# A change to a kernel

A Trainium2 kernel in Tile for eight cores. Each change is traced through the code before it is run; then its result is given, and at the end why.

## The inputs

From the reference program:

~~~python
D_MODEL = 1024
BATCH = 1
SEQ = 2048
DEPTH = 2
CHUNK = 64
TM_HEAD = 64
TM_WIDTH = D_MODEL // 2
TM_HEADS = TM_WIDTH // TM_HEAD
TM_DECAY_RANK = 64
TM_AICL_RANK = 64
TM_LN_EPS = 64e-5
SC_WIDTH = D_MODEL // 2
SC_KERNEL = 3
CF_WIDTH = D_MODEL // 2
CF_KERNEL = 31
SSD_HEAD = 64
SSD_WIDTH = D_MODEL // 2
SSD_HEADS = SSD_WIDTH // SSD_HEAD
SSD_STATE = 128
SSD_GROUPS = 2
SSD_HPG = SSD_HEADS // SSD_GROUPS
SSD_CONV = 4
SSD_XBC = SSD_WIDTH + 2 * SSD_GROUPS * SSD_STATE
TM_COLS = 4 * TM_WIDTH + TM_DECAY_RANK + TM_AICL_RANK
SC_COLS = 4 * SC_WIDTH
EVEN_COLS = TM_COLS + SC_COLS
CF_COLS = 3 * CF_WIDTH
SSD_COLS = SSD_WIDTH + SSD_XBC + SSD_HEADS
ODD_COLS = CF_COLS + SSD_COLS
NORM_EPS = 1e-6
kernel_name = "hybrid_rwkv7_shortconv_conformer_ssd_trunk"
_first_inputs = setup_float32
_narrow_inputs = setup_float32
~~~

The reference program's inputs, by name, type and shape, before any split over the cores:

~~~text
x: bfloat16 [1, 2048, 1024]
c: bfloat16 [1, 1024]
ada_w: bfloat16 [2, 1024, 3072]
ada_b: bfloat16 [2, 3072]
norm_pre: bfloat16 [2, 1024]
norm_post: bfloat16 [2, 1024]
ev_w_in: bfloat16 [1, 1024, 4224]
ev_w_out: bfloat16 [1, 1024, 1024]
tm_mu: bfloat16 [1, 2176]
tm_w0: bfloat16 [1, 512]
tm_w2: bfloat16 [1, 64, 512]
tm_a0: bfloat16 [1, 512]
tm_a2: bfloat16 [1, 64, 512]
tm_k_k: bfloat16 [1, 8, 64]
tm_k_a: bfloat16 [1, 8, 64]
tm_r_k: bfloat16 [1, 8, 64]
tm_lnx_g: bfloat16 [1, 512]
tm_lnx_b: bfloat16 [1, 512]
sc_conv_w: bfloat16 [1, 3, 512]
od_w_in: bfloat16 [1, 1024, 3080]
od_w_out: bfloat16 [1, 1024, 1024]
cf_conv_w: bfloat16 [1, 31, 512]
cf_conv_b: bfloat16 [1, 512]
cf_ln_g: bfloat16 [1, 512]
cf_ln_b: bfloat16 [1, 512]
ssd_conv_w: bfloat16 [1, 4, 1024]
ssd_conv_b: bfloat16 [1, 1024]
ssd_dt_bias: bfloat16 [1, 8]
ssd_a_log: bfloat16 [1, 8]
ssd_d: bfloat16 [1, 8]
ssd_norm_g: bfloat16 [1, 512]
~~~

## The kernel

This version passes the check below. Parts that the changes do not touch are left out, as marked.

~~~python
import math
import ml_dtypes
import numpy as np
import concourse.bass as bass
from concourse import mybir
from concourse.replica_groups import get_cc_xor_peer_info
BF = mybir.dt.bfloat16
F32 = mybir.dt.float32
ACTF = mybir.ActivationFunctionType
ALU = mybir.AluOpType
GROUPS = [list(range(8))]
ALL = ("core_a", "core_b", "hbm")
def input_shard_spec():
    return {
        "ada_w": (None, None, ALL),
        "ada_b": (None, ALL),
    }
def _consts():
    b = {}
    p = np.arange(128)
    blk = p // 64
    same = blk[:, None] == blk[None, :]
# ... lines 23 to 31 left out
        lm = ((r // (2 * s)) == (c // (2 * s))) & ((r // s) % 2 == 1) & ((c // s) % 2 == 0)
# ... lines 33 to 86 left out
def kernel(tc, ins, outs):
    nc = tc.nc
    ins = {k: (v[:, :] if len(v.shape) == 2 else v[:, :, :]) for k, v in ins.items()}
    V, A, P, G, S = nc.vector, nc.scalar, nc.tensor, nc.gpsimd, nc.sync
    mult, add, sub = ALU.mult, ALU.add, ALU.subtract
# ... lines 92 to 94 left out
    CLOG = 0.5 * math.exp(-0.5)
    from contextlib import ExitStack
    es = ExitStack()
    with es:
        const = es.enter_context(tc.sbuf_pool(name="const", bufs=1))
        wpool = es.enter_context(tc.sbuf_pool(name="wpool", bufs=4))
        psum = es.enter_context(tc.psum_pool(name="psum", bufs=8))
        rot = es.enter_context(tc.sbuf_pool(name="rot", bufs=2))
        def last_on(e):
            return next(i for i in reversed(nc.cur_bb.bb.instructions) if i.engine == e)
        ET = mybir.EngineType
        L0 = ExitStack()
        l0 = L0.enter_context(tc.sbuf_pool(name="l0", bufs=1))
        LB = ExitStack()
        lb = LB.enter_context(tc.sbuf_pool(name="lb", bufs=1))
        es.enter_context(tc.manual_schedule(engines={mybir.EngineType.SP}))
        def ps(shape, dt=F32):
            return psum.tile(shape, dt, name="ps", tag="b", bufs=6)
        def psf(shape, dt=F32):
            return psum.tile(shape, dt, name="psf", tag="f", bufs=2)
        adaw = []
        crow = const.tile([8, 128], BF, name="crow")
        S.dma_start(out=crow[:], in_=ins["c"][0].rearrange("(t p) -> t p", p=128))
        NB = arr.shape[1] - 128
        identt = const.tile([128, 128], BF, name="identt")
        A.dma_start(out=identt[:], in_=cb_d[:, NB:])
        vr1 = const.tile([64, 128], BF, name="vr1")
        vr2 = const.tile([128, 128], BF, name="vr2")
        vr4 = const.tile([96, 128], BF, name="vr4")
# ... lines 124 to 128 left out
        def vload(eng, t, key, ap, n):
            eng.dma_start(out=(vr4 if t else vr1)[vo[t] : vo[t] + n, :], in_=ap)
            voff[key] = (t, vo[t])
            vo[t] += n
        def row128(ap):
            return ap.rearrange("(t p) -> t p", p=128)
        def hd128(nm):
            return ins[nm][0].rearrange("(t a) d -> t (a d)", a=2)
# ... lines 137 to 141 left out
        adab = const.tile([1, 768], BF, name="adab")
        A.dma_start(out=adab[:], in_=ins["ada_b"].rearrange("l f -> (l f)").unsqueeze(0))
        def load_ada(l):
            t = wpool.tile([128, 8, 512], BF, name="w", tag="w")
            adaw.append(t)
            S.dma_start(
                out=t[:, :, 0:384], in_=ins["ada_w"][l].rearrange("(k p) f -> p k f", p=128)
            )
# ... lines 150 to 152 left out
        x = l0.tile([128, 2, 1024], BF, name="x")
        xh = lb.tile([2, 1024], BF, name="xh")
# ... lines 155 to 160 left out
        cb = const.tile([128, NB], BF, name="cb")
        cf = const.tile([128, farr.shape[1]], F32, name="cf")
        def C(k):
            if k == "ident":
                return identt[:]
            o, n = off[k]
            return cb[:, o : o + n]
        def CF(k):
            o, n = foff[k]
            return cf[:, o : o + n]
        ident = C("ident")
        A.dma_start(out=cf[:], in_=cf_d[:])
        w2a = const.tile([65, 512], BF, name="w2a")
        a2t = const.tile([128, 512], BF, name="a2t")
        G.dma_start(out=w2a[0:64, :], in_=ins["tm_w2"][0])
        G.dma_start(out=w2a[64:65, :], in_=ins["tm_w0"])
        G.dma_start(out=a2t[64:128, :], in_=ins["tm_a2"][0])
        def wload(src, c0, n):
            t = wpool.tile([128, 8, 512], BF, name="w", tag="w")
            S.dma_start(
                out=t[:, :, 0:n], in_=src[:, c0 : c0 + n].rearrange("(k p) f -> p k f", p=128)
            )
            return t
        ev = ins["ev_w_in"][0]
        wd_t = const.tile([128, 8, 128], BF, name="wd_t")
# ... lines 186 to 189 left out
        nfm = const.tile([128, 1], F32, name="nfm")
        o_nf = foff["nf"][0]
        V.tensor_copy(nfm[:], cf[:, bass.ds(pid_v + o_nf, 1)])
        ltm = const.tile([128, 2, 8], F32, name="ltm")
        V.tensor_copy(ltm[:, 0], cf[:, bass.ds(pid_v * 8 + foff["lt"][0], 8)])
        V.tensor_scalar(ltm[:, 1], ltm[:, 0], -1.0, 1.0, mult, add)
        def transposes(dst_ps, pairs):
            for out_ap, in_ap, idn in pairs:
                P.transpose(out_ap, in_ap, idn)
        def rsqrt_small(out, in_, shape_p, n, scale, eps):
            t = rot.tile([128, 8], F32, name="rq", tag="rq")
            V.tensor_scalar(t[0:shape_p, 0:n], in_, scale, eps, mult, add)
            G.tensor_tensor(out, t[0:shape_p, 0:n], CF("mhalf")[0:shape_p, 0:n], ALU.pow)
        pt = ps([128, 8], BF)
        P.transpose(pt[:, :], crow[:], ident[0:8, 0:8])
        cth = const.tile([128, 8], F32, name="cth")
        A.activation(cth[:], pt[:], ACTF.Tanh, scale=0.5)
        ca = const.tile([128, 8], BF, name="ca")
        V.scalar_tensor_tensor(ca[:], cth[:], 1.0, pt[:], add, mult)
        every = [None, None]
        def ada(l):
            mrow = const.tile([1, 384], F32, name="mrow", tag="mrow")
            every[l] = const.tile([8, 384], F32, name="every%d" % l)
            pm = ps([128, 512])
            for k in range(8):
                P.matmul(
                    pm[0:1, 0:384], ca[:, k : k + 1], adaw[l][:, k, 0:384], start=k == 0, stop=k == 7
                )
            V.scalar_tensor_tensor(
                mrow[:],
                pm[0:1, 0:384],
                0.5,
                adab[:, l * 384 : (l + 1) * 384],
                mult,
                add,
            )
            with tc.collective(replica_groups=GROUPS, shared_outs=[every[l][:]], sems=1) as cc:
                (recv,) = cc.sems
                inc = cc.remote_dma_broadcast_einops(
                    every[l][:], mrow[:], remote_sem=recv, repeat="R p f -> S (R p) f"
                )
                cc.wait_inc(recv, inc, acquire=[every[l][:]])
        ada(0)
        gsc = const.tile([1, 8], F32, name="gsc")
        def gate(ap):
            S.dma_start(out=gsc[0:1, 0 : ap.shape[1]], in_=ap)
# ... lines 236 to 247 left out
        wv = wload(ev, 1024, 512)
# ... lines 249 to 253 left out
        h3 = const.tile([8, 3], BF, name="h3")
# ... lines 255 to 257 left out
        npost = l0.tile([128, 2, 1024], BF, name="npost")
# ... lines 259 to 267 left out
        def norm_rows(src, np_, dst, n):
            ss = rot.tile([128, 2], F32, name="ss", tag="ss")
            for a in range(n):
                junk = rot.tile([128, 1024], BF, name="junk", tag="junk", bufs=2)
# ... lines 272 to 274 left out
            rs = rot.tile([128, 2], F32, name="rs", tag="rs")
# ... lines 276 to 280 left out
        xr = lb.tile([128, 2, 1024], BF, name="xr", tag="xr")
        xhr = lb.tile([2, 1024], BF, name="xhr", tag="sq")
        norm_rows(x[:], 128, xr[:], 2)
        norm_rows(xh[:], 2, xhr[:], 1)
        vt1 = const.tile([128, 64], F32, name="vt1")
        pt = ps([128, 64], BF)
        P.transpose(pt[:], vr1[:], ident[0:64, 0:64])
        V.tensor_copy(vt1[:], pt[:])
        vt4 = const.tile([128, 96], F32, name="vt4")
        def vc(key, i, n=1):
            t, o = voff[key]
            return (vt4 if t else vt1)[:, o + i : o + i + n]
        omu = const.tile([128, 17], F32, name="omu")
        muh = const.tile([128, 17], F32, name="muh")
# ... lines 295 to 298 left out
        a0h = const.tile([128, 4], F32, name="a0h")
        V.tensor_scalar(a0h[:], vc("a0", 0, 4), 0.5, None, mult)
        kah = const.tile([128, 8], F32, name="kah")
        V.tensor_scalar(kah[:, 0:4], vc("ka", 0, 4), 0.5, None, mult)
        V.tensor_scalar(kah[:, 4:8], vc("ka", 0, 4), -0.5, 1.0, mult, add)
        modT = const.tile([128, 2, 24], F32, name="modT")
        Gm = const.tile([128, 2, 8], F32, name="Gm")
        def make_mod(l):
            pt = ps([128, 3, 8])
            for j in range(3):
                P.transpose(pt[:, j, :], every[l][:, j * 128 : (j + 1) * 128], CF("id8")[0:8, :])
            V.tensor_copy(modT[:, l].rearrange("p (r j) -> p j r", j=3), pt[:])
            V.scalar_tensor_tensor(
                Gm[:, l], modT[:, l, 8:16], 1.0, vc("npre", l * 8, 8), add, mult
            )
        make_mod(0)
        gp = const.tile([128, 2, 1024], BF, name="gp")
        def make_gp(l):
            for R, c0, n, d0 in ((5, 128, 256, 0), (6, 0, 384, 256), (7, 0, 384, 640)):
                pg = psf([128, 512])
                P.matmul(
                    pg[:, 0:n],
                    ident[0:8, R : R + 1].broadcast_to([8, 128]),
                    evb[l][:, c0 : c0 + n],
                    start=True,
                    stop=True,
                )
                gc = rot.tile([128, 384], BF, name="gc", tag="gc")
                A.activation(gc[:, 0:n], pg[:, 0:n], ACTF.Copy, scale=32.0)
                G.tensor_tensor(gp[:, l, d0 : d0 + n], gc[:, 0:n], npost[:, l, d0 : d0 + n], mult)
# ... lines 329 to 351 left out
        def halo_T(xr, n, hT, l):
            pt = ps([128, 8, 32], BF)
            for k in range(8):
                P.transpose(pt[:, k, 0:n], xr[0:n, k * 128 : (k + 1) * 128], ident[0:n, 0:n])
            t = rot.tile([128, 8, 32], F32, name="ht", tag="ht", bufs=1)
            V.tensor_tensor(
                t[:, :, 0:n], pt[:, :, 0:n], Gm[:, l].unsqueeze(2).broadcast_to([128, 8, n]), mult
            )
            V.tensor_tensor(
                t[:, :, 0:n], t[:, :, 0:n], modT[:, l, 0:8].unsqueeze(2).broadcast_to([128, 8, n]), add
            )
            V.tensor_scalar(hT[:, :, 0:n], t[:, :, 0:n], nfm[:], None, mult)
        hT = l0.tile([128, 8, 258], BF, name="hT")
        to_T(xr, hT, 2, 0)
        halo_T(xhr, 2, hT, 0)
        def proj(w, c, hT, c0, n, m=128, pf=None):
            p = (pf or ps)([128, 512])
            for k in range(8):
                P.matmul(
                    p[0:m, 0:n], w[:, k, c : c + m], hT[:, k, c0 : c0 + n], start=k == 0, stop=k == 7
                )
            return p
        def tshift(w, c, dst, j, pf=None):
            p = proj(w, c, hT, 0, 258, pf=pf)
            t = rot.tile([128, 256], F32, name="tsh", tag="tsh" if pf is None else "tshf")
            A.activation(t[:], p[:, 1:257], ACTF.Copy, scale=muh[:, j : j + 1])
            V.scalar_tensor_tensor(dst, p[:, 2:258], omu[:, j : j + 1], t[:], mult, add)
        wdad = lb.tile([128, 256], BF, name="wdad")
        tshift(wd_t, 0, wdad[:], 16)
        twd = lb.tile([65, 256], BF, name="twd")
        V.memset(twd[64:65, :], 1.0)
        A.activation(twd[0:64, :], wdad[0:64, :], ACTF.Tanh)
        kt = lb.tile([128, 4, 256], BF, name="kt")
        rt = l0.tile([128, 4, 256], BF, name="rt")
        vt = l0.tile([128, 4, 256], BF, name="vt")
        gt = l0.tile([128, 4, 256], BF, name="gt")
        half = lambda t, a: t[:, :, a * 128 : (a + 1) * 128]
        def head_stat(sqt, scale, eps, op0, op1):
            pss = ps([128, 8])
            for i in range(4):
                P.matmul(pss[:], sqt(i), C("sel")[:, i * 8 : (i + 1) * 8], start=i == 0, stop=i == 3)
            st = rot.tile([128, 8], F32, name="st", tag="hst")
            V.tensor_scalar(st[:], pss[:], scale, eps, op0, op1)
            rs = rot.tile([128, 8], BF, name="rsh", tag="rsh")
            G.tensor_tensor(rs[:], st[:], CF("mhalf")[:, 0:8], ALU.pow)
            return rs
        def head_bcast(rs):
            pb = ps([128, 4, 128])
            for i in range(4):
                for e in range(2):
                    P.matmul(
                        pb[e * 64 : e * 64 + 64, i],
                        rs[:, 2 * i + e : 2 * i + e + 1].broadcast_to([128, 64]),
                        ident,
                        start=True,
                        stop=True,
                    )
            return pb
# ... lines 410 to 413 left out
        eL = lb.tile([128, 4, 256], BF, name="eL")
        eLn = lb.tile([128, 4, 256], BF, name="eLn")
        sgs = []
        for a in range(2):
            pq = ps([128, 512])
            P.matmul(pq[:], twd[:, a * 128 : (a + 1) * 128], w2a[:], start=True, stop=True)
            sg = rot.tile([128, 512], F32, name="sg", tag="sg", bufs=2)
# ... lines 421 to 425 left out
        kkn = lb.tile([128, 4, 256], BF, name="kkn")
        sq = lb.tile([128, 4, 256], BF, name="sq", tag="sq")
# ... lines 428 to 440 left out
        tha = lb.tile([128, 4, 256], BF, name="tha")
        for i in range(4):
# ... lines 443 to 445 left out
            )
            A.activation(tha[:, i], pa[:], ACTF.Tanh, scale=0.5, bias=a0h[:, i : i + 1])
        for a in range(2):
            pb = head_bcast(krs[a])
            kv_ = kkn[:, :, a * 128 : (a + 1) * 128]
            V.tensor_tensor(kv_, kv_, pb[:], mult)
        for i in range(4):
            tshift(wv, i * 128, vt[:, i], 8 + i)
        ada(1)
        kf = l0.tile([128, 4, 256], BF, name="kf")
        for i in range(4):
            V.tensor_scalar(kf[:, i], tha[:, i], kah[:, i : i + 1], kah[:, 4 + i : 5 + i], mult, add)
        V.tensor_mul(kf[:], kf[:], kt[:])
        bneg = lb.tile([128, 4, 256], BF, name="bneg")
        V.tensor_scalar(bneg[:], tha[:], -0.5, -0.5, mult, add)
        V.tensor_mul(bneg[:], bneg[:], kkn[:])
        AR = l0.tile([128, 4, 2, 2, 128], BF, name="AR")
        r4 = lambda t: t[:].rearrange("p i (a t) -> p i a t", a=2)
        Bt = lb.tile([128, 4, 256], BF, name="Bt")
        Kt = lb.tile([128, 4, 256], BF, name="Kt")
        for i in range(4):
# ... lines 467 to 470 left out
            G.tensor_copy(av[:, :, :, 0:1], kv_[:, :, :, 0:1])
        V.tensor_mul(Bt[:], bneg[:], eLn[:])
        V.tensor_mul(Kt[:], kf[:], eLn[:])
        V.tensor_mul(AR[:, :, :, 1, :], r4(rt), r4(eL))
        BK = lb.tile([128, 2, 4, 256], BF, name="BK", tag="xr")
        Bh, Kh = BK[:, 0], BK[:, 1]
        c4 = lambda t: t.rearrange("p i (c t) -> p (i c) t", c=4)
        eLC = lb.tile([128, 16], F32, name="eLC")
        V.tensor_copy(eLC[:], c4(eL[:])[:, :, 63])
        eLCb = eLC[:].unsqueeze(2).broadcast_to([128, 16, 64])
        G.tensor_tensor(c4(Bh), c4(Bt[:]), eLCb, mult)
        V.tensor_tensor(c4(Kh), c4(Kt[:]), eLCb, mult)
        Dg = l0.tile([128, 16, 64], BF, name="Dg")
        G.tensor_tensor(Dg[:], C("i64").unsqueeze(1).broadcast_to([128, 16, 64]), eLCb, mult)
        U = 16
        AV = l0.tile([128, U, 128], BF, name="AV")
        Vt = l0.tile([128, 2, 8, 64], BF, name="Vt")
        Bb = l0.tile([128, 2, 8, 2, 64], BF, name="Bb")
        Kb = l0.tile([128, 2, 8, 2, 64], BF, name="Kb")
        G.memset(Bb[:], 0.0)
        G.memset(Kb[:], 0.0)
        AVv = AV[:].rearrange("p (e i a) d -> p e a i d", e=2, i=4)
        pt = ps([128, 2, 4, 2, 64], BF)
# ... lines 494 to 498 left out
        for src, dst in ((Bh, Bb), (Kh, Kb)):
            pt = ps([128, 2, 8, 64], BF)
            for a in range(2):
                for i in range(4):
                    P.transpose(pt[:, a, 2 * i : 2 * i + 2], src[:, i, a * 128 : (a + 1) * 128], ident)
            for c in range(2):
                A.copy(dst[c * 64 : c * 64 + 64, :, :, c, :], pt[c * 64 : c * 64 + 64])
# ... lines 506 to 512 left out
        AM = l0.tile([128, U, 512], BF, name="AM")
        LB.close()
        LC = ExitStack()
        lcx = LC.enter_context(tc.sbuf_pool(name="lc", bufs=1, reuse_waits="tile"))
        NA = lcx.tile([128, U, 128], BF, name="NA")
        def unit(u):
            e, i, a = u // 8, (u // 2) % 4, u % 2
            return e, i, a, slice(e * 64, e * 64 + 64), 2 * i + e
        for g in range(4):
            pn = ps([128, 4, 128])
            for uu in range(4):
                u = g * 4 + uu
                e, i, a, pp, h = unit(u)
                P.matmul(
                    pn[:, uu], AR[pp, i, a, 0, :], Bt[pp, i, a * 128 : (a + 1) * 128], start=True, stop=True
                )
            A.copy(NA[:, g * 4 : g * 4 + 4], pn[:])
            for uu in range(4):
                u = g * 4 + uu
                e, i, a, pp, h = unit(u)
                pA = ps([128, 512])
                rhs = AR[pp, i, a].rearrange("p w t -> p (w t)")
                P.matmul(pA[:, 0:256], Bt[pp, i, a * 128 : (a + 1) * 128], rhs, start=True, stop=True)
                P.matmul(pA[:, 256:512], Kt[pp, i, a * 128 : (a + 1) * 128], rhs, start=True, stop=True)
                if uu % 2 == 0:
                    V.tensor_tensor(AM[:, u], pA[:], C("mask4"), mult)
                else:
                    A.copy(AM[:, u], pA[:])
                    (G if uu == 1 else V).tensor_tensor(AM[:, u], AM[:, u], C("mask4"), mult)
        bc4 = lambda k: C(k).unsqueeze(1).broadcast_to([128, 4, 128])
        T = [None] * 4
        TT = [None] * 4
        for g in range(4):
            us = slice(g * 4, g * 4 + 4)
            T[g] = lcx.tile([128, 4, 128], BF, name="T", tag="T%d" % g, bufs=1)
            TT[g] = lcx.tile([128, 4, 128], BF, name="TT", tag="TT%d" % g, bufs=1)
            eng = G if g >= 2 else V
            eng.tensor_tensor(T[g][:], NA[:, us], bc4("lm0"), mult)
            eng.tensor_tensor(T[g][:], T[g][:], bc4("ident"), add)
            V.tensor_tensor(TT[g][:], AM[:, us, 0:128], bc4("lm0t"), mult)
            V.tensor_tensor(TT[g][:], TT[g][:], bc4("ident"), add)
        t_pool = last_on(ET.Pool)
        make_mod(1)
        pt = ps([128, 96], BF)
        P.transpose(pt[:], vr4[:], ident[0:96, 0:96])
        A.copy(vt4[:], pt[:])
        vt2 = const.tile([128, 128], BF, name="vt2")
        pt = ps([128, 128], BF)
        P.transpose(pt[:], vr2[:], ident)
        A.activation(vt2[:], pt[:], ACTF.Copy, scale=0.5)
        vt3 = const.tile([128, 32], BF, name="vt3")
        V.tensor_scalar(vt3[:], vc("sdw", 0, 32), 0.5, None, mult)
        clh = const.tile([128, 8], F32, name="clh")
        V.tensor_scalar(clh[:, 0:4], vc("clg", 0, 4), 0.5, None, mult)
        V.tensor_scalar(clh[:, 4:8], vc("clb", 0, 4), 0.5, None, mult)
        ngh = const.tile([128, 4], F32, name="ngh")
        V.tensor_scalar(ngh[:], vc("ng", 0, 4), 0.5, None, mult)
        with tc.issue_after(last_on(ET.DVE)):
            evb = []
            for l in range(2):
                eb = l0.tile([8, 384], BF, name="evb%d" % l)
                V.tensor_copy(eb[:], every[l][:])
                evb.append(eb)
            scbh = const.tile([128, 8], F32, name="scbh")
            V.tensor_scalar(scbh[:], vc("scb", 0, 8), 0.5, None, mult)
            clq = const.tile([128, 8], F32, name="clq")
            V.tensor_scalar(clq[:], clh[:], 0.5, None, mult)
            nega = const.tile([8, 1], F32, name="nega")
            A.activation(nega[:], h3[:, 2:3], ACTF.Exp)
            V.tensor_scalar(nega[:], nega[:], -1.0, None, mult)
        with tc.issue_after(t_pool):
            scd = const.tile([128, 12, 128], BF, name="scd")
            G.tensor_tensor(
                scd[:],
                ident.unsqueeze(1).broadcast_to([128, 12, 128]),
                vc("scw", 0, 12).unsqueeze(2).broadcast_to([128, 12, 128]),
                mult,
            )
            rkb = const.tile([128, 4, 128], BF, name="rkb")
            G.tensor_tensor(
                rkb[:],
                C("headblk").unsqueeze(1).broadcast_to([128, 4, 128]),
                vc("rk", 0, 4).unsqueeze(2).broadcast_to([128, 4, 128]),
# ... lines 596 to 598 left out
        for k in range(1, 6):
            sz = 1 << k
            XT = [None] * 4
            def ocols(t, par):
                return t.rearrange("p u (b w s) -> p u b w s", w=2, s=sz)[:, :, :, par]
            def ucols(t, uu, par):
                return t[:, uu].rearrange("p (b w s) -> p b w s", w=2, s=sz)[:, :, par]
            for g in range(4):
                us = slice(g * 4, g * 4 + 4)
                Ak = lcx.tile([128, 4, 128], BF, name="Ak", tag="Ak%d" % g, bufs=2 if g else 1)
                (V if k == 1 or g == 0 else G).tensor_tensor(Ak[:], NA[:, us], bc4("lm%d" % k), mult)
                px = ps([128, 4, 128])
                for uu in range(4):
                    P.matmul(px[:, uu], Ak[:, uu], TT[g][:, uu], start=True, stop=True)
                XT[g] = lcx.tile([128, 4, 128], BF, name="XT", tag="XT%d" % g, bufs=1)
                A.copy(XT[g][:], px[:])
            for g in range(4):
                for w in (1, 0):
# ... lines 617 to 630 left out
                    if on_a:
                        A.copy(ov_, pv_)
                    else:
                        V.tensor_tensor(ov_, pv_, ov_, add)
        WU = l0.tile([128, U, 128], BF, name="WU")
        YQ = l0.tile([128, U, 128], BF, name="YQ")
        for g in range(4):
            e = g // 2
            ov = 64 - 64 * e
            pk = ps([128, 4, 64])
            for uu in range(4):
# ... lines 642 to 652 left out
        LD = ExitStack()
        ld = LD.enter_context(tc.sbuf_pool(name="ld", bufs=1, reuse_waits="tile"))
        Gp = l0.tile([128, 4, 4, 128], BF, name="Gp")
        EX = const.tile([128, 4, 192], BF, name="EX")
        with tc.issue_after(t_pool):
            G.memset(Gp[:], 0.0)
            G.memset(EX[:], 0.0)
        Xf = ld.tile([128, 4, 4, 128], BF, name="Xf", tag="ZZ")
        G.memset(Xf[:], 0.0)
        Dgv = Dg[:].rearrange("p (i c) d -> p i c d", i=4)
        prk = ld.tile([128, 4, 256], BF, name="prk")
        G.tensor_tensor(prk[:], rt[:], kf[:], mult)
        for ii in range(2):
            pg = ps([128, 2, 4, 64])
            for i2 in range(2):
                i = ii * 2 + i2
                for a in range(2):
                    for e in range(2):
                        u = e * 8 + i * 2 + a
                        P.matmul(
                            pg[e * 64 : e * 64 + 64, i2, a * 2 : a * 2 + 2].rearrange("p c d -> p (c d)"),
                            WU[:, u, e * 64 : e * 64 + 64],
                            Bb[:, a, 2 * i + e].rearrange("p c d -> p (c d)"),
                            start=True,
                            stop=True,
                        )
            for e in range(2):
                pp = slice(e * 64, e * 64 + 64)
                V.tensor_tensor(
                    Gp[pp, ii * 2 : ii * 2 + 2, :, e * 64 : e * 64 + 64],
                    pg[pp],
                    Dgv[pp, ii * 2 : ii * 2 + 2],
                    add,
                )
        Z = [C("z0").unsqueeze(1).broadcast_to([128, 4, 128])]
        ZE, ZO = [None], [None]
        for c in range(4):
            a, cc_ = c // 2, c % 2
            px = ps([128, 4, 64])
            for i in range(4):
                for e in range(2):
                    h = 2 * i + e
                    u = e * 8 + i * 2 + a
                    ov = 64 - 64 * e
                    o_ap = px[e * 64 : e * 64 + 64, i]
                    P.matmul(o_ap, Bb[:, a, h, cc_], WU[:, u, ov : ov + 64], start=True, stop=False)
                    P.matmul(o_ap, Kb[:, a, h, cc_], Vt[:, a, h], start=False, stop=True)
            A.copy(Xf[0:64, c, :, 64:128], px[0:64])
            A.copy(Xf[64:128, c, :, 0:64], px[64:128])
        for c in range(4):
            pz = ps([128, 4, 128])
            for i in range(4):
                P.matmul(pz[:, i], Gp[:, i, c, :], Z[c][:, i], start=True, stop=True)
            if c < 3:
                zn = ld.tile([128, 4, 128], BF, name="Z", tag="Z%d" % c)
# ... lines 708 to 717 left out
        EXa = ld.tile([128, 8, 4, 192], BF, name="EXa", tag="EXa")
# ... lines 719 to 727 left out
        bv = ld.tile([128, 4, 256], BF, name="bv")
# ... lines 729 to 752 left out
        ZZ = ld.tile([128, 6, 4, 128], BF, name="ZZ", tag="ZZ")
# ... lines 754 to 778 left out
        Sall = ld.tile([128, 8, 256], BF, name="Sall", tag="ZZ")
# ... lines 780 to 790 left out
        SE = ld.tile([128, 4, 64], BF, name="SE")
        SO = ld.tile([128, 4, 64], BF, name="SO")
# ... lines 793 to 798 left out
        make_gp(0)
        make_gp(1)
        ycat = l0.tile([128, 8, 256], BF, name="ycat")
        for i in range(4):
            tshift(wg, i * 128, gt[:, i], 12 + i, psf)
            tg = rot.tile([128, 256], BF, name="tgf", tag="thgf")
            A.activation(tg[:], gt[:, i], ACTF.Tanh)
            V.scalar_tensor_tensor(gt[:, i], tg[:], 1.0, gt[:, i], add, mult)
        for i in range(4):
            pc = proj(wsc, i * 128, hT, 0, 258, pf=psf)
            cs = rot.tile([128, 258], BF, name="cs", tag="cs")
            A.copy(cs[:], pc[:, 0:258])
            ph = proj(wsh, i * 128, hT, 0, 258, pf=psf)
            ch = rot.tile([128, 258], BF, name="ch", tag="ch")
            V.tensor_mul(ch[:], ph[:, 0:258], cs[:])
            pb = proj(wsb, i * 128, hT, 2, 256, pf=psf)
            bs = rot.tile([128, 256], BF, name="bs", tag="bs")
# ... lines 816 to 821 left out
            th = rot.tile([128, 256], BF, name="thg", tag="thgf")
# ... lines 823 to 826 left out
        wdt = const.tile([128, 8, 8], BF, name="wdt")
# ... lines 828 to 834 left out
        def send_to(cc, arm, dst_rank, out_ap, in_ap, sem):
            rank = arm.logical % 8
            peer = get_cc_xor_peer_info(arm.logical, rank ^ dst_rank, node_id_4=arm.node_id_4)
            cc.remote_dma(
                out_ap,
                in_ap,
                remote_sem=sem,
                pid=peer.peer_pid,
                routing_id=peer.peer_routing_id,
                dma_engine_mask=peer.peer_dma_mask,
            )
        def incs_from(arm, ranks):
            me = arm.logical % 8
            base = arm.logical - me
            return sum(
                bin(get_cc_xor_peer_info(base + r, r ^ me, node_id_4=arm.node_id_4).peer_dma_mask).count("1")
                for r in ranks
            )
        lgb = vc("lg", 0, 4).unsqueeze(2).broadcast_to([128, 4, 128])
        yst = {}
        def y_stat(a):
# ... lines 856 to 865 left out
            ysq = ld.tile([128, 4, 128], BF, name="ysq", tag="ysq", bufs=2)
            A.activation(ysq[:], py[:], ACTF.Square)
            rs = head_stat(lambda i: ysq[:, i], 1.0 / 64, 64e-5, mult, add)
            ysb = ld.tile([128, 4, 128], BF, name="ysb", tag="ysb", bufs=2)
            V.tensor_tensor(ysb[:], py[:], lgb, mult)
            yst[a] = rs, ysb
        def y_tail(a):
            rs, ysb = yst[a]
            pb = head_bcast(rs)
            V.tensor_tensor(ysb[:], ysb[:], pb[:], mult)
            V.tensor_tensor(ysb[:], ysb[:], half(bv, a), add)
            V.tensor_tensor(half(ycat[:, 0:4], a), ysb[:], half(gt, a), mult)
        x1 = const.tile([128, 2, 1024], BF, name="x1")
        xr1 = const.tile([128, 2, 1024], BF, name="xr1", tag="xx")
        hT1 = const.tile([128, 8, 286], BF, name="hT1")
        hsel = const.tile([30, 1024], BF, name="hsel")
        tmpo_ = ld.tile([128, 2, 1024], F32, name="tmpo", tag="EXa")
        tmpo = [tmpo_[:, a] for a in range(2)]
        sso = [rot.tile([128, 2], F32, name="sso", tag="sso") for a in range(2)]
        pos = {}
        def out_b(a):
            for hf in range(2):
                pos[a, hf] = (ps if a else psf)([128, 512])
                for k in range(4, 8):
                    P.matmul(
                        pos[a, hf][:],
                        ycat[:, k, a * 128 : (a + 1) * 128],
                        wo[0][hf][:, k, :],
                        start=k == 4,
                        stop=False,
                    )
        def out_a(a):
            for hf in range(2):
# ... lines 899 to 908 left out
                junk = rot.tile([128, 1024], BF, name="junk", tag="junk", bufs=2)
                A.activation(junk[:, 0:512], po[:], ACTF.Square, accum_out=sso[a][:, hf : hf + 1])
                V.tensor_tensor(tmpo[a][:, sl], po[:], gp[:, 0, sl], mult)
        def rs_of(ssx, scale, eps, p=slice(0, 128)):
            s1 = rot.tile([128, 1], F32, name="s1", tag="s1", bufs=4)
            V.tensor_scalar(s1[p], ssx[p, 0:1], ssx[p, 1:2], eps, add, add)
            if scale != 1.0:
                V.tensor_scalar(s1[p], s1[p], scale, None, mult)
            rs = rot.tile([128, 1], F32, name="rs1", tag="rs1", bufs=4)
            G.tensor_tensor(rs[p], s1[p], CF("mhalf")[p, 0:1], ALU.pow)
            return rs
        def x1_part(a):
            rs = rs_of(sso[a], 1.0, 1024e-6)
            ssx = rot.tile([128, 2], F32, name="ssx", tag="ssx")
            for hf in range(2):
                sl = slice(hf * 512, hf * 512 + 512)
                V.scalar_tensor_tensor(x1[:, a, sl], tmpo[a][:, sl], rs[:], x[:, a, sl], mult, add)
                junk = rot.tile([128, 1024], BF, name="junk", tag="junk", bufs=2)
                A.activation(junk[:, 0:512], x1[:, a, sl], ACTF.Square, accum_out=ssx[:, hf : hf + 1])
            rs = rs_of(ssx, 1.0 / 1024, 1024e-6)
            V.tensor_scalar(xr1[:, a], x1[:, a], rs[:], None, mult)
# ... lines 930 to 968 left out
        LX = ExitStack()
        lx = LX.enter_context(tc.sbuf_pool(name="lx", bufs=1, reuse_waits="tile"))
        cfd = lx.tile([128, 124, 128], BF, name="cfd")
        sdd = lx.tile([128, 32, 128], BF, name="sdd")
# ... lines 973 to 976 left out
        szz = l1.tile([128, 4, 256], BF, name="szz")
        sgg = l1.tile([128, 4, 256], BF, name="sgg")
        def gproj(w, dst):
            for i in range(4):
                pz = proj(w, i * 128, hT1, 30, 256)
                th = rot.tile([128, 256], BF, name="thg", tag="thg")
                A.activation(th[:], pz[:, 0:256], ACTF.Tanh, scale=0.5)
                V.scalar_tensor_tensor(dst[:, i], th[:], 1.0, pz[:, 0:256], add, mult)
        gproj(wz, szz)
        def diag(eng, dst, w0, n, vt):
            eng.tensor_tensor(
                dst,
                ident.unsqueeze(1).broadcast_to([128, n, 128]),
                vt[:, w0 : w0 + n].unsqueeze(2).broadcast_to([128, n, 128]),
                mult,
            )
# ... lines 993 to 995 left out
        dty = l1.tile([8, 256], F32, name="dty")
        V.tensor_scalar(dty[:], pdt[:], h3[:, 1:2], None, add)
        dta = l1.tile([8, 256], F32, name="dta")
# ... lines 999 to 1001 left out
        dtv = l1.tile([8, 256], F32, name="dtv")
        V.scalar_tensor_tensor(dtv[:], dty[:], 0.0, dta[:], ALU.max, add)
        V.tensor_scalar(dta[:], dtv[:], nega[:], None, mult)
        acs = l1.tile([8, 256], F32, name="acs")
        V.memset(dty[:], 1.0)
        V.tensor_tensor_scan(acs[:], dty[:], dta[:], 0.0, mult, add)
        ahl = l1.tile([128, 256], BF, name="ahl")
# ... lines 1009 to 1011 left out
        eac = l1.tile([128, 256], BF, name="eac")
# ... lines 1013 to 1018 left out
        dtT = l1.tile([128, 2, 8], F32, name="dtT")
        nacs = l1.tile([128, 2, 8], F32, name="nacs")
        V.tensor_copy(dtT[:], ptd[:, :, 0])
        V.tensor_scalar(nacs[:], ptd[:, :, 1], -1.0, None, mult)
        Mh = l1.tile([128, 8, 384], BF, name="Mh", tag="Mh")
        aend = l1.tile([128, 8], F32, name="aend")
# ... lines 1025 to 1037 left out
        dec = l1.tile([128, 2, 8], F32, name="dec")
# ... lines 1039 to 1041 left out
        EX1 = const.tile([128, 520], BF, name="EX1")
        A.activation(EX1[:, 512:520], aend[:], ACTF.Exp)
        gproj(wcg, sgg)
        Dv = l1.tile([128, 4], F32, name="Dv")
# ... lines 1046 to 1052 left out
        xbc = l1.tile([128, 8, 256], BF, name="xbc")
        xcs = {}
        def x_proj(ti):
            w, c0 = (wxs, ti * 128) if ti < 4 else (wbc, (ti - 4) * 128)
            px = proj(w, c0, hT1, 27, 259)
            xcs[ti] = rot.tile([128, 259], BF, name="xc", tag="xc")
            A.copy(xcs[ti][:], px[:, 0:259])
        def x_conv(ti):
            pc = ps([128, 256])
            for j in range(4):
                P.matmul(pc[:], sdd[:, j * 8 + ti], xcs[ti][:, j : j + 256], start=j == 0, stop=j == 3)
            hb = rot.tile([128, 256], BF, name="hb", tag="hb")
            V.tensor_scalar(hb[:], pc[:], scbh[:, ti : ti + 1], None, add)
            th = rot.tile([128, 256], BF, name="thg", tag="thg")
            A.activation(th[:], hb[:], ACTF.Tanh)
            V.scalar_tensor_tensor(xbc[:, ti], th[:], 1.0, hb[:], add, mult)
        cbt = l1.tile([128, 2, 384], BF, name="cbt")
        Btm = l1.tile([128, 2, 2, 128], BF, name="Btm")
        xdw = l1.tile([128, 2, 2, 8, 64], BF, name="xdw", tag="xdw")
# ... lines 1072 to 1109 left out
        dtd = l1.tile([128, 2, 8], F32, name="dtd")
# ... lines 1111 to 1131 left out
        big = l1.tile([128, 8 * 1032], BF, name="big", tag="big")
# ... lines 1133 to 1140 left out
        yl = l1.tile([128, 4, 256], BF, name="yl")
        ebc = l1.tile([128, 4, 256], BF, name="ebc")
# ... lines 1143 to 1154 left out
        ut = l1.tile([128, 4, 286], BF, name="ut")
        for i in range(4):
            pg = proj(wglu, i * 128, hT1, 0, 286, pf=psf)
            th = rot.tile([128, 286], BF, name="thu", tag="thu")
# ... lines 1159 to 1162 left out
        ycat1 = l1.tile([128, 8, 256], BF, name="ycat1")
# ... lines 1164 to 1166 left out
        CH = [(0, 128), (128, 128)]
        def rows(c):
            t0, n = CH[c]
            return t0 // 128, slice(t0 % 128, t0 % 128 + n)
        def cols(t, c):
            t0, n = CH[c]
            return t[:, :, t0 : t0 + n]
        def conv(c):
# ... lines 1175 to 1185 left out
            uc = l1.tile([128, 4, 128], BF, name="uc", tag="uc", bufs=2)
# ... lines 1187 to 1191 left out
        def ln_mean(c):
            t0, n = CH[c]
            uc = ucs[c][:, :, 0:n]
            b4 = lambda t: t.unsqueeze(2).broadcast_to([128, 4, n])
            pmu = ps([128, 128])
            for i in range(4):
                P.matmul(pmu[:, 0:n], C("m512"), uc[:, i], start=i == 0, stop=i == 3)
            V.tensor_tensor(uc, uc, pmu[:, 0:n].unsqueeze(1).broadcast_to([128, 4, n]), sub)
            usq = l1.tile([128, 4, 128], BF, name="usq", tag="usq")
            A.activation(usq[:, :, 0:n], uc, ACTF.Square)
            lns[c] = usq
        def ln_var(c):
# ... lines 1204 to 1210 left out
            urf = rot.tile([128, 1], F32, name="urf", tag="urf")
            V.tensor_scalar(urf[0:n], pvv[0:n], 1e-5, None, add)
            urs = rot.tile([128, 1], BF, name="urs", tag="urs")
# ... lines 1214 to 1216 left out
        def ln_out(c):
# ... lines 1218 to 1227 left out
            th = l1.tile([128, 4, 128], BF, name="thc", tag="thc")
# ... lines 1229 to 1232 left out
        def ssd_out(a):
            for hf in range(2):
                po1[a, hf] = ps([128, 512])
                for k in range(4, 8):
                    P.matmul(
                        po1[a, hf][:],
                        ycat1[:, k, a * 128 : (a + 1) * 128],
                        wo[1][hf][:, k, :],
                        start=k == 4,
                        stop=False,
                    )
        x2 = const.tile([128, 2, 1024], BF, name="x2", tag="xx")
        def final_part(c):
            t0, n = CH[c]
            a, p = rows(c)
            ss = rot.tile([128, 2], F32, name="ss2", tag="ss2")
            tmp = l1.tile([128, 1024], F32, name="ot2", tag="ot2", bufs=1)
            for hf in range(2):
# ... lines 1251 to 1254 left out
                junk = rot.tile([128, 1024], BF, name="junk", tag="junk", bufs=2)
# ... lines 1256 to 1258 left out
            V.scalar_tensor_tensor(x2[p, a], tmp[p], rs[p], x1[p, a], mult, add)
        def send_out(cc, k, c, dst):
            a, p = rows(c)
            for arm in tc.SwitchCoreId([ET.Pool], n=512):
                rank = arm.logical % 8
                if rank == 0:
                    if k == 0:
                        cc.wait_entry_barrier(synchronizes=[dst[:]])
                    cc.wait_inc(cc.sems[k], incs_from(arm, range(1, 8)), acquire=[dst[p]], expected_ns=3000)
                else:
                    send_to(cc, arm, 0, dst[p, rank - 1], x2[p, a], cc.sems[k])
        def store_out(c, src):
            t0, n = CH[c]
            a, p = rows(c)
            A.dma_start(out=outs[0][0, t0 : t0 + n, :], in_=x2[p, a])
            with tc.If(pid_s == 0):
                S.dma_start(
                    out=outs[0][0, 256:2048, :].rearrange("(r t) f -> t r f", t=256)[t0 : t0 + n],
                    in_=src[p],
                )
# ... lines 1279 to 1283 left out
        Fd = l1.tile([128, 8, 8], F32, name="Fd")
        Wd = l1.tile([128, 8, 8], F32, name="Wd")
# ... lines 1286 to 1290 left out
        Wb = l1.tile([128, 8, 8], BF, name="Wb")
# ... lines 1292 to 1303 left out
        Sin = l1.tile([128, 512], BF, name="Sin")
        V.tensor_add(Sin[:], Sst[:, 0], Sst[:, 1])
        ysq1 = l1.tile([128, 4, 256], BF, name="ysq1", tag="sq1")
        prs = ps([128, 2])
        for i in range(4):
# ... lines 1309 to 1314 left out
            t = rot.tile([128, 256], BF, name="yo", tag="yo")
# ... lines 1316 to 1320 left out
        rsd = l1.tile([128, 2], BF, name="rsd")
# ... lines 1322 to 1343 left out
        OUT0 = l1.tile([128, 7, 1024], BF, name="OUT0", tag="big")
# ... lines 1345 to 1356 left out
        OUT1 = lo.tile([128, 7, 1024], BF, name="OUT1")
# ... lines 1358 to 1362 left out
~~~

## The check

Each version is built for the chip and then run in the instruction-level simulator with its race detector on. The run must end, and the outputs must be finite and agree with the reference within bounds. A version can fail by a data race, a semaphore race, a deadlock, NaN or inf, wrong values, a read of memory that it has not written, or a refusal by the build. The simulator fills memory that was never written with NaN and refuses most reads of bytes that still belong to an earlier tile. Tile gives a tile its slot at its first write; tiles of one tag take their slots in the order in which the code first writes them, while other ready work may be reordered; a deadlock over slots is found when the kernel is built.

## Change 1, to the kernel above

~~~diff
--- before.py
+++ after.py
@@ -449,12 +449,11 @@
             pb = head_bcast(krs[a])
             kv_ = kkn[:, :, a * 128 : (a + 1) * 128]
             V.tensor_tensor(kv_, kv_, pb[:], mult)
-        for i in range(4):
-            tshift(wv, i * 128, vt[:, i], 8 + i)
-        ada(1)
         kf = l0.tile([128, 4, 256], BF, name="kf")
         for i in range(4):
-            V.tensor_scalar(kf[:, i], tha[:, i], kah[:, i : i + 1], kah[:, 4 + i : 5 + i], mult, add)
+            A.activation(
+                kf[:, i], tha[:, i], ACTF.Identity, scale=kah[:, i : i + 1], bias=kah[:, 4 + i : 5 + i]
+            )
         V.tensor_mul(kf[:], kf[:], kt[:])
         bneg = lb.tile([128, 4, 256], BF, name="bneg")
         V.tensor_scalar(bneg[:], tha[:], -0.5, -0.5, mult, add)
@@ -472,6 +471,9 @@
         V.tensor_mul(Bt[:], bneg[:], eLn[:])
         V.tensor_mul(Kt[:], kf[:], eLn[:])
         V.tensor_mul(AR[:, :, :, 1, :], r4(rt), r4(eL))
+        for i in range(4):
+            tshift(wv, i * 128, vt[:, i], 8 + i)
+        ada(1)
         BK = lb.tile([128, 2, 4, 256], BF, name="BK", tag="xr")
         Bh, Kh = BK[:, 0], BK[:, 1]
         c4 = lambda t: t.rearrange("p i (c t) -> p (i c) t", c=4)
@@ -485,10 +487,8 @@
         U = 16
         AV = l0.tile([128, U, 128], BF, name="AV")
         Vt = l0.tile([128, 2, 8, 64], BF, name="Vt")
-        Bb = l0.tile([128, 2, 8, 2, 64], BF, name="Bb")
-        Kb = l0.tile([128, 2, 8, 2, 64], BF, name="Kb")
-        G.memset(Bb[:], 0.0)
-        G.memset(Kb[:], 0.0)
+        Bb = l0.tile([128, 2, 8, 64], BF, name="Bb")
+        Kb = l0.tile([128, 2, 8, 64], BF, name="Kb")
         AVv = AV[:].rearrange("p (e i a) d -> p e a i d", e=2, i=4)
         pt = ps([128, 2, 4, 2, 64], BF)
         for a in range(2):
@@ -501,8 +501,7 @@
             for a in range(2):
                 for i in range(4):
                     P.transpose(pt[:, a, 2 * i : 2 * i + 2], src[:, i, a * 128 : (a + 1) * 128], ident)
-            for c in range(2):
-                A.copy(dst[c * 64 : c * 64 + 64, :, :, c, :], pt[c * 64 : c * 64 + 64])
+            A.copy(dst[:], pt[:])
         for a in range(2):
             pv = ps([128, 512])
             for i in range(4):
@@ -514,7 +513,7 @@
         LB.close()
         LC = ExitStack()
         lcx = LC.enter_context(tc.sbuf_pool(name="lc", bufs=1, reuse_waits="tile"))
-        NA = lcx.tile([128, U, 128], BF, name="NA")
+        NA = l0.tile([128, U, 128], BF, name="NA")
         def unit(u):
             e, i, a = u // 8, (u // 2) % 4, u % 2
             return e, i, a, slice(e * 64, e * 64 + 64), 2 * i + e
@@ -527,18 +526,19 @@
                     pn[:, uu], AR[pp, i, a, 0, :], Bt[pp, i, a * 128 : (a + 1) * 128], start=True, stop=True
                 )
             A.copy(NA[:, g * 4 : g * 4 + 4], pn[:])
-            for uu in range(4):
-                u = g * 4 + uu
-                e, i, a, pp, h = unit(u)
-                pA = ps([128, 512])
-                rhs = AR[pp, i, a].rearrange("p w t -> p (w t)")
-                P.matmul(pA[:, 0:256], Bt[pp, i, a * 128 : (a + 1) * 128], rhs, start=True, stop=True)
-                P.matmul(pA[:, 256:512], Kt[pp, i, a * 128 : (a + 1) * 128], rhs, start=True, stop=True)
-                if uu % 2 == 0:
-                    V.tensor_tensor(AM[:, u], pA[:], C("mask4"), mult)
-                else:
-                    A.copy(AM[:, u], pA[:])
-                    (G if uu == 1 else V).tensor_tensor(AM[:, u], AM[:, u], C("mask4"), mult)
+            with tc.issue_after(last_on(ET.Activation)):
+                for uu in range(4):
+                    u = g * 4 + uu
+                    e, i, a, pp, h = unit(u)
+                    pA = ps([128, 512])
+                    rhs = AR[pp, i, a].rearrange("p w t -> p (w t)")
+                    P.matmul(pA[:, 0:256], Bt[pp, i, a * 128 : (a + 1) * 128], rhs, start=True, stop=True)
+                    P.matmul(pA[:, 256:512], Kt[pp, i, a * 128 : (a + 1) * 128], rhs, start=True, stop=True)
+                    if uu % 2 == 0:
+                        V.tensor_tensor(AM[:, u], pA[:], C("mask4"), mult)
+                    else:
+                        A.copy(AM[:, u], pA[:])
+                        (G if uu == 1 else V).tensor_tensor(AM[:, u], AM[:, u], C("mask4"), mult)
         bc4 = lambda k: C(k).unsqueeze(1).broadcast_to([128, 4, 128])
         T = [None] * 4
         TT = [None] * 4
@@ -552,47 +552,15 @@
             V.tensor_tensor(TT[g][:], AM[:, us, 0:128], bc4("lm0t"), mult)
             V.tensor_tensor(TT[g][:], TT[g][:], bc4("ident"), add)
         t_pool = last_on(ET.Pool)
-        make_mod(1)
         pt = ps([128, 96], BF)
         P.transpose(pt[:], vr4[:], ident[0:96, 0:96])
         A.copy(vt4[:], pt[:])
-        vt2 = const.tile([128, 128], BF, name="vt2")
-        pt = ps([128, 128], BF)
-        P.transpose(pt[:], vr2[:], ident)
-        A.activation(vt2[:], pt[:], ACTF.Copy, scale=0.5)
-        vt3 = const.tile([128, 32], BF, name="vt3")
-        V.tensor_scalar(vt3[:], vc("sdw", 0, 32), 0.5, None, mult)
-        clh = const.tile([128, 8], F32, name="clh")
-        V.tensor_scalar(clh[:, 0:4], vc("clg", 0, 4), 0.5, None, mult)
-        V.tensor_scalar(clh[:, 4:8], vc("clb", 0, 4), 0.5, None, mult)
-        ngh = const.tile([128, 4], F32, name="ngh")
-        V.tensor_scalar(ngh[:], vc("ng", 0, 4), 0.5, None, mult)
-        with tc.issue_after(last_on(ET.DVE)):
-            evb = []
-            for l in range(2):
-                eb = l0.tile([8, 384], BF, name="evb%d" % l)
-                V.tensor_copy(eb[:], every[l][:])
-                evb.append(eb)
-            scbh = const.tile([128, 8], F32, name="scbh")
-            V.tensor_scalar(scbh[:], vc("scb", 0, 8), 0.5, None, mult)
-            clq = const.tile([128, 8], F32, name="clq")
-            V.tensor_scalar(clq[:], clh[:], 0.5, None, mult)
-            nega = const.tile([8, 1], F32, name="nega")
-            A.activation(nega[:], h3[:, 2:3], ACTF.Exp)
-            V.tensor_scalar(nega[:], nega[:], -1.0, None, mult)
         with tc.issue_after(t_pool):
             scd = const.tile([128, 12, 128], BF, name="scd")
             G.tensor_tensor(
                 scd[:],
                 ident.unsqueeze(1).broadcast_to([128, 12, 128]),
                 vc("scw", 0, 12).unsqueeze(2).broadcast_to([128, 12, 128]),
-                mult,
-            )
-            rkb = const.tile([128, 4, 128], BF, name="rkb")
-            G.tensor_tensor(
-                rkb[:],
-                C("headblk").unsqueeze(1).broadcast_to([128, 4, 128]),
-                vc("rk", 0, 4).unsqueeze(2).broadcast_to([128, 4, 128]),
                 mult,
             )
         flat = lambda t: t.rearrange("p u t -> p (u t)")
@@ -606,7 +574,7 @@
             for g in range(4):
                 us = slice(g * 4, g * 4 + 4)
                 Ak = lcx.tile([128, 4, 128], BF, name="Ak", tag="Ak%d" % g, bufs=2 if g else 1)
-                (V if k == 1 or g == 0 else G).tensor_tensor(Ak[:], NA[:, us], bc4("lm%d" % k), mult)
+                (V if k <= 2 or g == 0 else G).tensor_tensor(Ak[:], NA[:, us], bc4("lm%d" % k), mult)
                 px = ps([128, 4, 128])
                 for uu in range(4):
                     P.matmul(px[:, uu], Ak[:, uu], TT[g][:, uu], start=True, stop=True)
@@ -632,6 +600,40 @@
                         A.copy(ov_, pv_)
                     else:
                         V.tensor_tensor(ov_, pv_, ov_, add)
+        ak_pool = last_on(ET.Pool)
+        make_mod(1)
+        vt2 = const.tile([128, 128], BF, name="vt2")
+        pt = ps([128, 128], BF)
+        P.transpose(pt[:], vr2[:], ident)
+        A.activation(vt2[:], pt[:], ACTF.Copy, scale=0.5)
+        vt3 = const.tile([128, 32], BF, name="vt3")
+        V.tensor_scalar(vt3[:], vc("sdw", 0, 32), 0.5, None, mult)
+        clh = const.tile([128, 8], F32, name="clh")
+        V.tensor_scalar(clh[:, 0:4], vc("clg", 0, 4), 0.5, None, mult)
+        V.tensor_scalar(clh[:, 4:8], vc("clb", 0, 4), 0.5, None, mult)
+        ngh = const.tile([128, 4], F32, name="ngh")
+        V.tensor_scalar(ngh[:], vc("ng", 0, 4), 0.5, None, mult)
+        with tc.issue_after(last_on(ET.DVE)):
+            evb = []
+            for l in range(2):
+                eb = l0.tile([8, 384], BF, name="evb%d" % l)
+                V.tensor_copy(eb[:], every[l][:])
+                evb.append(eb)
+            scbh = const.tile([128, 8], F32, name="scbh")
+            V.tensor_scalar(scbh[:], vc("scb", 0, 8), 0.5, None, mult)
+            clq = const.tile([128, 8], F32, name="clq")
+            V.tensor_scalar(clq[:], clh[:], 0.5, None, mult)
+            nega = const.tile([8, 1], F32, name="nega")
+            A.activation(nega[:], h3[:, 2:3], ACTF.Exp)
+            V.tensor_scalar(nega[:], nega[:], -1.0, None, mult)
+        with tc.issue_after(ak_pool):
+            rkb = const.tile([128, 4, 128], BF, name="rkb")
+            G.tensor_tensor(
+                rkb[:],
+                C("headblk").unsqueeze(1).broadcast_to([128, 4, 128]),
+                vc("rk", 0, 4).unsqueeze(2).broadcast_to([128, 4, 128]),
+                mult,
+            )
         WU = l0.tile([128, U, 128], BF, name="WU")
         YQ = l0.tile([128, U, 128], BF, name="YQ")
         for g in range(4):
@@ -654,7 +656,7 @@
         ld = LD.enter_context(tc.sbuf_pool(name="ld", bufs=1, reuse_waits="tile"))
         Gp = l0.tile([128, 4, 4, 128], BF, name="Gp")
         EX = const.tile([128, 4, 192], BF, name="EX")
-        with tc.issue_after(t_pool):
+        with tc.issue_after(ak_pool):
             G.memset(Gp[:], 0.0)
             G.memset(EX[:], 0.0)
         Xf = ld.tile([128, 4, 4, 128], BF, name="Xf", tag="ZZ")
@@ -666,16 +668,18 @@
             pg = ps([128, 2, 4, 64])
             for i2 in range(2):
                 i = ii * 2 + i2
-                for a in range(2):
-                    for e in range(2):
-                        u = e * 8 + i * 2 + a
-                        P.matmul(
-                            pg[e * 64 : e * 64 + 64, i2, a * 2 : a * 2 + 2].rearrange("p c d -> p (c d)"),
-                            WU[:, u, e * 64 : e * 64 + 64],
-                            Bb[:, a, 2 * i + e].rearrange("p c d -> p (c d)"),
-                            start=True,
-                            stop=True,
-                        )
+                for c in range(2):
+                    cs = slice(c * 64, c * 64 + 64)
+                    for a in range(2):
+                        for e in range(2):
+                            u = e * 8 + i * 2 + a
+                            P.matmul(
+                                pg[e * 64 : e * 64 + 64, i2, a * 2 + c],
+                                WU[cs, u, e * 64 : e * 64 + 64],
+                                Bb[cs, a, 2 * i + e],
+                                start=True,
+                                stop=True,
+                            )
             for e in range(2):
                 pp = slice(e * 64, e * 64 + 64)
                 V.tensor_tensor(
@@ -695,8 +699,9 @@
                     u = e * 8 + i * 2 + a
                     ov = 64 - 64 * e
                     o_ap = px[e * 64 : e * 64 + 64, i]
-                    P.matmul(o_ap, Bb[:, a, h, cc_], WU[:, u, ov : ov + 64], start=True, stop=False)
-                    P.matmul(o_ap, Kb[:, a, h, cc_], Vt[:, a, h], start=False, stop=True)
+                    cs = slice(cc_ * 64, cc_ * 64 + 64)
+                    P.matmul(o_ap, Bb[cs, a, h], WU[cs, u, ov : ov + 64], start=True, stop=False)
+                    P.matmul(o_ap, Kb[cs, a, h], Vt[cs, a, h], start=False, stop=True)
             A.copy(Xf[0:64, c, :, 64:128], px[0:64])
             A.copy(Xf[64:128, c, :, 0:64], px[64:128])
         for c in range(4):
@@ -796,8 +801,9 @@
         Sv = Sall[:].rearrange("p c f -> p (c f)")
         V.tensor_copy(SE[0:64].rearrange("p i d -> p (i d)"), Sv[0:64, bass.ds(pid_v * 256, 256)])
         V.tensor_copy(SO[64:128].rearrange("p i d -> p (i d)"), Sv[64:128, bass.ds(pid_v * 256, 256)])
-        make_gp(0)
-        make_gp(1)
+        with tc.issue_after(ak_pool):
+            make_gp(0)
+            make_gp(1)
         ycat = l0.tile([128, 8, 256], BF, name="ycat")
         for i in range(4):
             tshift(wg, i * 128, gt[:, i], 12 + i, psf)
~~~

### Trace

1. The hunks, in diff order.
 - The `vt` projections and `ada(1)` move below the `AR` write. `kf` goes from a Vector `tensor_scalar` to a Scalar `activation` with Identity.
 - `Bb` and `Kb` shrink from `[128,2,8,2,64]` to `[128,2,8,64]`. Their memsets go, and one `A.copy(dst[:], pt[:])` fills each.
 - `NA` moves from pool `lc` to pool `l0`.
 - The `AM` loop sits inside `tc.issue_after(last_on(ET.Activation))`.
 - `make_mod(1)`, `vt2`, `vt3`, `clh`, `ngh`, `evb`, `scbh`, `clq`, `nega` and `rkb` move behind the k loop. `ak_pool` is a new name.
 - `Ak` at k=2 goes to Vector.
 - The `Gp`/`EX` memsets and `make_gp` are queued behind `ak_pool`.
 - The `pg` matmuls now contract 64 rows `cs` and write 64 columns each. The `px` matmuls contract 64 rows too.

2. `kf` on Scalar. Old: `tha*kah[i] + kah[4+i]`. New: scale `kah[:, i : i + 1]`, bias `kah[:, 4 + i : 5 + i]`, both `[128,1]` F32. The Trainium skill's ScalarE page gives `func(scale * in + bias)` with per-partition pointer operands, so the value is equal. `kah` and `tha` are written above. The input and output are SBUF BF, which is legal.

3. Does anything read `vt` or `every[1]` before its new writer? `kf`, `bneg`, `Bt`, `Kt` and `AR` read `tha`, `kah`, `kt`, `kkn`, `eLn`, `rt` and `eL`. The first use of `vt` can only be at the left-out lines after the `AVv` view, and `every[1]` is read in `make_mod(1)` and `evb`, both later still. Lines 467 to 470, left out, sit in the `av` loop and are not shown. On slots: `wv` and `adaw[1]` are held in `wpool` a little longer, but no printed `wload` lies between the old and new positions, so the order of tag `w` against SP's fixed order is unaltered there.

4. `Bb`, `Kb` contents. `pt` is `[128,2,8,64]`; eight transposes fill it, a = 0,1 and i = 0..3, each writing two 64-column heads. `A.copy(dst[:], pt[:])` covers all 128 partitions and 1024 elements of `dst`, so the missing memset leaves no unwritten byte. Old block c held rows c*64..c*64+63 and zeros elsewhere; contracting only `cs` gives the same sum. Left-out lines could hold further readers; none is printed.

5. Space. `Bb` and `Kb` go from 4096 to 2048 bytes per partition each, saving 4096. `NA` is 16*128*2 = 4096. `l0` is level, `lc` loses 4096. `NA` is written by `A.copy(NA[:, g * 4 : g * 4 + 4], pn[:])` before `T` and `Ak` read it, and `l0` remains open through the k loop. No overflow follows.

6. `issue_after`. The last Activation instruction at the block's start is the copy into `NA` of the same g. The `A.copy(AM...)` instructions come later in program order anyway, so an edge from them to the copy points backward and cannot cycle. The copy depends only on `pn`. `ak_pool` is likewise earlier than the memsets, `rkb` and the `make_gp` Pool work; at k=5, g=3, `Ak` is on Pool, so a Pool instruction exists.

7. Moved constants. `scd` keeps its place after `A.copy(vt4[:], pt[:])`. `vt3`, `clh`, `ngh`, `scbh` and `rkb` read `vc`, whose tiles exist by then. `evb` is read in `make_gp`, still later; `rkb` is defined before the lines after `bv`. `Gp` memset, then `V.tensor_tensor(Gp[pp...` is a tracked order. The k=2 `Ak` on Vector reads and writes SBUF BF, legal.

8. `px`. For c=0, `cs` = 0:64 for every i and e; for c=1, `cs` = 64:128; c=2 is 0:64 again. Each `px` is a fresh tile, so within a bank one row tile is used. Trip i=0, e=0: `start=True` on `Bb`, then `start=False` on `Kb`, same row tile, same output. e=1 lands on partitions 64..127, a different column tile, which may share the bank. The next i's `start` clears bits only after the earlier pair has finished accumulating. `px` is sound.

9. `pg`. Shape `[128,2,4,64]` F32 is 512 columns, one 2 KiB bank. By hand, ii=0, i2=0:
 - c=0: `WU[0:64...]`, outputs (a0,e0) partitions 0..63 cols 0..63; (a0,e1) partitions 64..127; (a1,e0) cols 128..191; (a1,e1).
 - c=1: `WU[64:128...]`, (a0,e0) partitions 0..63, cols 64..127, then e1, then a1.
 - i2=1 returns to rows 0:64, in the same bank, cols 256 on.

 The operands start at partition 0 or 64, so the row tile is 0 or 64. The columns written are disjoint, and the values would match the old ones if the writes were ordered.

10. Is anything ordering a row-0 matmul against a row-64 matmul into this bank and the same quadrants? The old operands `WU[:, u, ...]` and `Bb[:, a, ...]` contracted all 128 rows, one row tile for the whole array. Now the c=0 group with e=0 and the c=1 group with e=0 write partitions 0..63 of one bank from different row tiles. The Trainium skill's PSUM page says different row tiles may not access the same bank at the same time and that software must synchronize them; two TensorE writes from different row tiles into one bank × quadrant raised the collision error from four fp32 columns per matmul. Here there are 64.

11. Does queue order close it? The TensorE page says matmuls on distinct row groups run concurrently, starting about 4 ns apart, and although completion is in program order, the streams overlap. Tile gives two TensorE instructions queue order only, which is enough except across row tiles. No wait, Vector read or change of `ps` tile sits between c=0 and c=1; the Vector add comes after all 16 matmuls. (a1,e0) with rows 0:64 is followed two instructions later by (a0,e0) with rows 64:128 on the same quadrants. The transition recurs at the turn to i2=1 and again for ii=1. The question stays open as a conflict.

12. Comparison with the other 64-row users: `pn` and `pA` use `pp` from e = u // 8, and a group of four u has a single e, so each bank there sees one row tile. `pg` is the printed place that mixes two.

13. Weighing: operands, initialization, space and queue edges close on printed lines. The `pg` bank receives unordered writes from row tiles 0 and 64 on every schedule, which is a PSUM bank conflict between two accesses that nothing orders. The values would be right if the detector did not cover pairs on one engine, which is the remaining route to a pass. The forecast is a data race at the `pg` matmuls.

Verdict before the run: it fails with a data race (chance of passing: 27 in 100).

### Result

The version failed with a data race.

~~~text
concourse.bass_interp.WorkerRaceCondition: Worker process crashed during simulation: 1 (exit code 1), 2 (exit code 1), 3 (exit code 1), 4 (exit code 1), 5 (exit code 1), 6 (exit code 1), 7 (exit code 1), 8 (exit code 1)
Worker 1 raised bass_rust.PsumBankConflict: PSUM bank conflict (core 0): PE WRITE(ps_1281) and the earlier PE WRITE(ps_1281) both use PSUM bank 0, partitions 0-31, and nothing orders them: the earlier instruction is PE instruction #1100 and engine PE is only synchronized with PE instructions through #1080. PSUM collision: two Tensor Engine matmuls from different row tiles (stationary operands at SBUF partitions 0 and 64, tiling mode 64x64) write the same PSUM bank quadrant (partitions 0-63 and 0-63) without ordering. The PE array runs different row tiles of one tiling mode concurrently; on trn [cut]
Prior Instruction I-1284 :  PE Matmult out=[dt.float32@ps_1281_set+128:[[512, 64], [1, 64]]] in=[dt.bfloat16@Bb_604_set+512:[[1024, 64], [1, 64]], dt.bfloat16@WU_1219_set+128:[[2048, 64], [1, 64]]] start_tensor_calc=True stop_tensor_calc=True tile_size=(64, 64) tile_position=(0, 0) ldweights=False  layer=timed_kernel
Current Instruction I-1286 :  PE Matmult out=[dt.float32@ps_1281_set+64:[[512, 64], [1, 64]]] in=[dt.bfloat16@Bb_604_set+65536:[[1024, 64], [1, 64]], dt.bfloat16@WU_1219_set+131072:[[2048, 64], [1, 64]]] start_tensor_calc=True stop_tensor_calc=True tile_size=(64, 64) tile_position=(64, 0) ldweights=False  layer=timed_kernel
Prior Instruction Traceback:
File "kernel.py", line 676, in kernel
P.matmul(
Current Instruction Traceback:
File "kernel.py", line 676, in kernel
P.matmul(
(T
~~~

## Trying a fix

Steps 10 and 11 found this. The message's `ps_1281` is `pg`: prior I-1284 has tile_position (0, 0), current I-1286 has (64, 0), both in bank 0. A repair must give each `cs` its own tile; step 12's printed neighbours need none.

~~~diff
--- before.py
+++ after.py
@@ -665,26 +665,26 @@
         prk = ld.tile([128, 4, 256], BF, name="prk")
         G.tensor_tensor(prk[:], rt[:], kf[:], mult)
-        for ii in range(2):
-            pg = ps([128, 2, 4, 64])
-            for i2 in range(2):
-                i = ii * 2 + i2
-                for c in range(2):
-                    cs = slice(c * 64, c * 64 + 64)
-                    for a in range(2):
-                        for e in range(2):
-                            u = e * 8 + i * 2 + a
-                            P.matmul(
-                                pg[e * 64 : e * 64 + 64, i2, a * 2 + c],
-                                WU[cs, u, e * 64 : e * 64 + 64],
-                                Bb[cs, a, 2 * i + e],
-                                start=True,
-                                stop=True,
-                            )
+        Gpc = Gp[:].rearrange("p i (a c) d -> p c i a d", c=2)
+        Dgc = Dgv.rearrange("p i (a c) d -> p c i a d", c=2)
+        for c in range(2):
+            pg = ps([128, 4, 2, 64])
+            cs = slice(c * 64, c * 64 + 64)
+            for i in range(4):
+                for a in range(2):
+                    for e in range(2):
+                        u = e * 8 + i * 2 + a
+                        P.matmul(
+                            pg[e * 64 : e * 64 + 64, i, a],
+                            WU[cs, u, e * 64 : e * 64 + 64],
+                            Bb[cs, a, 2 * i + e],
+                            start=True,
+                            stop=True,
+                        )
             for e in range(2):
                 pp = slice(e * 64, e * 64 + 64)
                 V.tensor_tensor(
-                    Gp[pp, ii * 2 : ii * 2 + 2, :, e * 64 : e * 64 + 64],
+                    Gpc[pp, c, :, :, e * 64 : e * 64 + 64],
                     pg[pp],
-                    Dgv[pp, ii * 2 : ii * 2 + 2],
+                    Dgc[pp, c],
                     add,
                 )
~~~

Each `pg` now takes stationary rows from one `cs` only, so no bank mixes row tiles 0 and 64. Two tiles of 4*2*64 = 512 columns are used, as before, with the same 32 matmuls and four adds. The strided views `Gpc` and `Dgc` pick chunk a*2+c for each i and a. The remaining risks are the legality of those views and a fault in left-out lines that the first one hid; neither is evident, so a pass is likely. Chance of passing: 85 in 100.

The patched version passed the check.

The pass confirms that separate `pg` tiles cure the fault under the check; the patched version was not run on a chip. Nothing of change 1 is lost, but each add into `Gp` now waits for all four i of its c, where the first two adds needed only i = 0 and 1. "A repair must give each `cs` its own tile" is too strict: a wait between the row tiles would also order the writes.

## Why change 1 failed

Different row tiles of one tiling mode may not write one bank and quadrant at the same time, and software must order them. The rule is in the message and on the Trainium skill's PSUM page; disjoint columns do not lift it. Before the change each product contracted all 128 rows, so each `pg` saw one row tile and queue order was enough. A chip would be exposed too: that page reports the collision error from four fp32 columns per matmul, and these have 64.

The trace in hindsight. Steps 9 to 11 decided it, and they hold. Step 11's pair, two instructions apart at the turn from c=0 to c=1, is the pair that the detector reported, and the 16 matmuls per `pg` recount correctly.

The result settles step 13's doubt: the detector does cover two writes by PE when they come from different row tiles of one tiling mode and share a bank and quadrant. The patched version keeps the rest of change 1, so the edits of steps 2 to 8 pass the check together, including the 64-row `px` matmuls; none was tested alone. Steps 3 and 4 rested partly on left-out lines (readers of `vt`, `Bb` and `Kb`).

To carry over. When a matmul's contraction is cut from 128 rows to 64-row halves or smaller row tiles, list the row start of every matmul into each PSUM tile. Two row tiles of one tiling mode writing the same bank and quadrants need separate PSUM tiles, or an ordering wait or explicit drain between the writes, even when their columns are disjoint.
